# A change to a kernel

A Trainium2 kernel in raw Bass for eight cores. Each change is traced through the code before it is run; then its result is given, and at the end why.

## The inputs

From the reference program:

~~~python
D_MODEL = 1024
BATCH = 8
SEQ = 2048
DEPTH = 1
DEC_BATCH = 128
DEC_SEQ = 8
PAST_LEN = 16384
MIX_WIDTH = D_MODEL
RET_HEADS = 4
RET_DK = (MIX_WIDTH // 2) // RET_HEADS
RET_DV = RET_DK
RET_W = RET_HEADS * RET_DK
HG_HEADS = 4
HG_DK = (MIX_WIDTH - RET_W) // HG_HEADS
HG_DV = HG_DK
HG_W = HG_HEADS * HG_DK
IN_COLS = 4 * RET_W + 4 * HG_W
D_FF = 4 * D_MODEL
CHUNK = 64
ROPE_BASE = 10000.0
NORM_EPS = 1e-6
def setup_inputs(seed: int = 0) -> dict:
    key = jax.random.key(seed)
    ks = jax.random.split(key, 16)
    f32 = jnp.float32
    nrm = lambda k, shape, s: jax.random.normal(k, shape, f32) * s
    return {
        "x_prompt": nrm(ks[0], (BATCH, SEQ, D_MODEL), 1.0),
        "x_sample": nrm(ks[1], (DEC_BATCH, DEC_SEQ, D_MODEL), 1.0),
        "state_ret": nrm(ks[2], (DEPTH, DEC_BATCH, RET_HEADS, RET_DK, RET_DV), 0.3),
        "state_hgrn": nrm(ks[3], (DEPTH, DEC_BATCH, HG_HEADS, HG_DK, HG_DV), 0.3),
        "norm_mix_w": 1.0 + nrm(ks[4], (DEPTH, D_MODEL), 0.02),
        "w_in": nrm(ks[5], (DEPTH, D_MODEL, IN_COLS), D_MODEL ** -0.5),
        "ret_norm_w": 1.0 + nrm(ks[6], (DEPTH, RET_DV), 0.02),
        "hgrn_norm_w": 1.0 + nrm(ks[7], (DEPTH, HG_DV), 0.02),
        "lb_logits": nrm(ks[8], (DEPTH + 1, HG_W), 0.5),
        "w_out": nrm(ks[9], (DEPTH, MIX_WIDTH, D_MODEL), MIX_WIDTH ** -0.5),
        "norm_ffn_w": 1.0 + nrm(ks[10], (DEPTH, D_MODEL), 0.02),
        "w_up": nrm(ks[11], (DEPTH, D_MODEL, D_FF), D_MODEL ** -0.5),
        "w_down": nrm(ks[12], (DEPTH, D_FF, D_MODEL), D_FF ** -0.5),
        "final_norm_w": 1.0 + nrm(ks[13], (D_MODEL,), 0.02),
    }
~~~

## The kernel

This version passes the check below. Parts that the changes do not touch are left out, as marked.

~~~python
import numpy as np
import ml_dtypes
from contextlib import ExitStack
import concourse.bass as bass
import concourse.mybir as mybir
from concourse.bass_utils import run_bass_kernel_spmd
F32 = mybir.dt.float32
BF16 = mybir.dt.bfloat16
AF = mybir.ActivationFunctionType
ALU = mybir.AluOpType
AX = mybir.AxisListType
NCORES = 8
NT = 17
D = 1024
DFF = 4096
EPS = 1e-6
# ... lines 17 to 30 left out
class Places:
# ... lines 32 to 34 left out
    def __call__(self, name, shape, dtype):
        n = 4 if dtype == F32 else 2
        for s in shape:
            n *= s
        t = self.nc.alloc_sbuf_tensor_at(name, [128] + list(shape), dtype, offset=self.at)
# ... lines 40 to 42 left out
def bc_mid(ap2, n):
    return ap2.unsqueeze(1).broadcast_to([128, n, ap2.shape[1]])
def bc_last(ap2, n):
    return ap2.unsqueeze(2).broadcast_to([128, ap2.shape[1], n])
def heads(ap2):
    return ap2.rearrange("p (h d) -> p h d", h=4)
def build_nc():
    nc = bass.Bass("TRN2", target_bir_lowering=False)
    def din(name, shape, dt=F32):
        return nc.dram_tensor(name, list(shape), dt, kind="ExternalInput").ap()
    def dout(name, shape, dt=F32):
        return nc.dram_tensor(name, list(shape), dt, kind="ExternalOutput").ap()
    x = din("x", [NT, 128, D])
    sret = din("sret", [4, 2, 128, 8, 128])
    shg = din("shg", [4, 2, 128, 8, 128])
    w_in = din("w_in", [8, 128, 8, 512])
    w_out = din("w_out", [128, 4, ROW + GAP])
    w_up = din("w_up", [8, 128, 2, ROW + GAP])
    w_down = din("w_down", [8, 128, 2, ROW + GAP])
    nmixT_d = din("nmixT", [128, 8])
# ... lines 63 to 73 stand in the diff
    srp = dout("srp", [4, 128, 128])
    shp = dout("shp", [4, 128, 128])
    srs = dout("srs", [4, 2, 128, 8, 128])
    shs = dout("shs", [4, 2, 128, 8, 128])
    wu_s = nc.dram_tensor("wu_s", [8, 128, 8, 512], BF16, kind="Internal").ap()
    wd_s = nc.dram_tensor("wd_s", [8, 128, 4, 1024], BF16, kind="Internal").ap()
    wo_s = nc.dram_tensor("wo_s", [128, 8, 1024], BF16, kind="Internal").ap()
    with ExitStack() as ctx:
        A = Places(nc, SBUF_BASE)
# ... lines 83 to 92 stand in the diff
        homl = A("homl", [4], F32)
        lbh = A("lbh", [4], F32)
        ss1 = A("ss1", [2, 1], F32)
        ss2 = A("ss2", [2, 1], F32)
        ss3 = A("ss3", [2, 1], F32)
        ssl = A("ssl", [2], F32)
        epst = A("epst", [1], F32)
        nmixT = A("nmixT", [8], F32)
        rowm = A("rowm", [16], F32)
        at_S = A.at
        Sr = A("Sr", [4, 128], F32)
        Sh = A("Sh", [4, 128], F32)
        qkT = A("qkT", [8, 128], BF16)
        ATm = A("ATm", [4, 128], BF16)
        ATh = A("ATh", [4, 128], BF16)
        sqr = A("sqr", [512], BF16)
# ... lines 109 to 113 left out
        rsr = A("rsr", [512], F32)
# ... lines 115 to 129 left out
        rt = [A(f"rt{k}", [8, 64], F32) for k in range(4)]
        B3 = [A(f"B3_{k}", [512], F32) for k in range(2)]
        B4 = [A(f"B4_{k}", [512], F32) for k in range(2)]
        cs = [A(f"cs{k}", [2, 2, 64], F32) for k in range(2)]
# ... lines 134 to 151 left out
        assert A1.at <= at_ogT + 8 * NT * 128 * 2
# ... lines 153 to 182 left out
        ps = [ctx.enter_context(nc.psum_tensor(f"ps{k}", [128, 512], F32))[:, :] for k in range(8)]
        def PS4(k):
            return heads(ps[k])
        def PST(k):
            return ps[k].bitcast(BF16).rearrange("p (k t) -> p k t", k=8)
        RING = (0, 1, 2)
        T0, T1, RA, RU, RO = 3, 4, 5, 6, 7
        def sem(name):
            return ctx.enter_context(nc.semaphore(name))
        d_cst = sem("d_cst")
        d_x = [sem(f"d_x{k}") for k in range(2)]
        d_wf = [sem(f"d_wf{k}") for k in range(4)]
        v_win = sem("v_win")
        a_win = sem("a_win")
        d_cs = [sem(f"d_cs{k}") for k in range(2)]
        d_c0 = sem("d_c0")
        d_stu = sem("d_stu")
        d_sto = sem("d_sto")
        d_std = sem("d_std")
        a_lb = sem("a_lb")
        v_lb = sem("v_lb")
# ... lines 204 to 209 stand in the diff
        a_hT = sem("a_hT")
        p_cb = {cb: sem(f"p_cb{cb}") for cb in range(8)}
        a_tanh = sem("a_tanh")
        a_silq = sem("a_silq")
        a_gate = sem("a_gate")
        a_gateh = sem("a_gateh")
        v_rotq = sem("v_rotq")
        v_rotk = sem("v_rotk")
        v_vp = sem("v_vp")
        a_vph = sem("a_vph")
        v_f = sem("v_f")
        a_ln = sem("a_ln")
        v_scan = sem("v_scan")
# ... lines 223 to 251 left out
        p_ssr = sem("p_ssr")
        p_ssh = sem("p_ssh")
        a_lr = sem("a_lr")
# ... lines 255 to 263 left out
        p_sss = sem("p_sss")
        v_t1s = sem("v_t1s")
        a_ls = sem("a_ls")
# ... lines 267 to 291 left out
        p_ph = sem("p_ph")
        v_x1 = sem("v_x1")
        v_xh = sem("v_xh")
        a_ss2 = sem("a_ss2")
        v_h2 = sem("v_h2")
        p_h2T = sem("p_h2T")
        a_h2T = sem("a_h2T")
        p_up = sem("p_up")
        a_rl = sem("a_rl")
        g_aT = sem("g_aT")
        v_aT = sem("v_aT")
        p_q = sem("p_q")
        p_dn = sem("p_dn")
# ... lines 305 to 311 stand in the diff
        for s_ in range(2, 17):
            if s_ == 16:
                units = [(cb, 16) for cb in CB_ORDER]
            else:
                i_ = s_ // 2 * 2
                units = [(cb, i) for cb in ((3, 7) if s_ % 2 else (5, 4)) for i in (i_, i_ + 1)] + [(cb, s_) for cb in (0, 1, 2, 6)]
            STEP[s_] = units
            ORDER += units
        bank_of = {(i, cb): RING[k % 3] for k, (cb, i) in enumerate(ORDER)}
        last_use = {ORDER[k]: ORDER[k - 3] for k in range(3, len(ORDER))}
        first = [sum(len(b) for b in BLOCKS[:k]) for k in range(len(BLOCKS) + 1)]
        EARLY = 6
        OP_BANKS = [[RING[(len(ORDER) + 2 * l + half) % 3] for half in range(2)] for l in range(3)]
# ... lines 325 to 334 left out
        def _(sp):
            def load_consts(pairs, done):
                for dst, src in pairs:
                    sp.dma_start(out=dst, in_=src).then_inc(done, 16)
# ... lines 339 to 342 left out
            def load_win(n):
                if n >= 4:
                    done = [k for k in range(n - 3) if (k in CAST_ACT) == (n - 4 in CAST_ACT)]
                    sp.wait_ge(a_win if n - 4 in CAST_ACT else v_win, len(done))
                sp.dma_start(out=wf[n % 4], in_=w_in[LOAD_ORDER[n // 2], :, 4 * (n % 2):4 * (n % 2) + 4, :]).then_inc(d_wf[n % 4], 16)
            def load_cs(p):
                if p >= 2:
                    sp.wait_ge(v_rotk, 2 * p - 2)
                sp.dma_start(out=cs[p % 2], in_=cs_d[p]).then_inc(d_cs[p % 2], 16)
            load_consts(((ident, ident_d), (lbt, lbl_d), (nmixT, nmixT_d)), d_c0)
            load_x_mixer(0)
            load_win(0)
            load_x_mixer(1)
# ... lines 356 to 372 stand in the diff
                load_x_mixer(i)
                if i % 2 == 0:
                    load_cs(i // 2)
            sp.wait_ge(d_sto, 16)
            sp.wait_ge(p_cb[CB_ORDER[1]], NT)
            sp.dma_start(out=wout, in_=wo_s).then_inc(d_wo, 16)
            def load_state(u):
                h, half = u // 2 % 4, u % 2
                src = (sret, shg)[u // 8]
                if u >= 4:
                    sp.wait_ge(d_s1[u % 4], 16 * (u // 4))
                elif u == 3:
                    sp.wait_ge(d_st, 32)
# ... lines 386 to 419 left out
            sp.wait_ge(p_cb[CB_ORDER[3]], NT)
# ... lines 421 to 424 left out
            for n in range(NPIECE):
                if n < 4:
                    sp.wait_ge(p_cb[CB_ORDER[4 + n]], NT)
                elif n == 4:
                    sp.wait_ge(v_h, NT)
                elif n == 5:
                    sp.wait_ge(p_hT, NT)
                    sp.wait_ge(v_ktT, NT)
# ... lines 433 to 435 left out
                if n == 5:
                    sp.wait_ge(v_scan, NT)
# ... lines 438 to 460 left out
            sp.dma_start(out=y[NT - 1][:, 512:1024], in_=xl[:, 512:1024]).then_inc(d_y[(NB - 1) % 2][1], 16)
            sp.wait_ge(a_yh, 1)
            sp.dma_start(out=y[NT - 1][:, 0:512], in_=xl[:, 0:512]).then_inc(d_yl, 16)
# ... lines 464 to 471 left out
        def _(g):
            g.memset(epst, EPS).then_inc(g_init, 1)
# ... lines 474 to 476 left out
            g.memset(ones, 1.0).then_inc(g_init, 1)
# ... lines 478 to 480 left out
            g.memset(scanm[:, 0, :].rearrange("p (n t) -> p n t", t=64)[:, :, 0:1], 0.0).then_inc(g_scanm, 1)
            g.memset(scanm[:, 1, :].rearrange("p (n t) -> p n t", t=8)[:, :, 0:1], 0.0).then_inc(g_scanm, 1)
            def stage(n):
                if n < 8:
                    g.dma_start(out=wu_s[n].rearrange("p (a k) n -> p a (k n)", a=2), in_=w_up[n, :, :, 0:ROW]).then_inc(d_stu, 16)
                elif n == 8:
                    g.dma_start(out=wo_s.rearrange("p (a k) n -> p a (k n)", a=4), in_=w_out[:, :, 0:ROW]).then_inc(d_sto, 16)
                elif n < 17:
                    g.dma_start(out=wd_s[n - 9].rearrange("p (a f) n -> p a (f n)", a=2), in_=w_down[n - 9, :, :, 0:ROW]).then_inc(d_std, 16)
            def rotated(i, first, second, dst):
                rv = rt[first], rt[second]
                x_cos = rv[0].rearrange("p (h two) d -> p h two d", two=2)
                x_sin = rv[1].rearrange("p (h two) d -> p h two d", two=2)
# ... lines 494 to 499 stand in the diff
                    g.wait_ge(p_qk, i - 1)
                rotated(i, 0, 1, qrot[i % 2]).then_inc(g_qrot, 1)
            def rotated_k(i):
                g.wait_ge(v_rotk, i + 1)
                if i >= 2:
                    g.wait_ge(p_ur, i - 1)
                rotated(i, 2, 3, ktm[i % 2]).then_inc(g_ktm, 1)
            def decayed_ret(j):
                g.wait_ge(v_Sr, j + 1)
                g.tensor_tensor(out=Sr, in0=Sr, in1=bc_last(gtab[:, 0, 1, :], 128), op=ALU.mult).then_inc(g_Sr, 1)
            def decayed_hg(j, c):
                g.wait_ge(v_Sh, 2 * j + c + 1)
                last = lastP[j // 2 % 2][:, :, j % 2, c:c + 1]
                g.tensor_tensor(out=Sh, in0=Sh, in1=last.broadcast_to([128, 4, 128]), op=ALU.mult).then_inc(g_Sh, 1)
            def normed_ret(j):
                g.wait_ge(v_t1r, j + 1)
                g.wait_ge(a_rr, j + 1)
                g.tensor_tensor(out=ogT[:, j, 0:4, :], in0=heads(t1r), in1=heads(rsr),
                                op=ALU.mult).then_inc(g_ogr, 1)
            def normed_hg(j):
                g.wait_ge(v_t1h, j + 1)
# ... lines 521 to 531 stand in the diff
            for s in range(2, 18):
                j = s - 2
                decayed_ret(j)
                decayed_hg(j, 0)
                if s < NT:
                    rotated_q(s)
                normed_ret(j)
                if s < NT:
# ... lines 540 to 545 stand in the diff
                h = 2 * (s % 2)
                g.wait_ge(v_t1s, s + 1)
                g.wait_ge(a_rs, s + 1)
                g.tensor_tensor(out=ogT[:, NT - 1, 4 * (s // 2) + h:4 * (s // 2) + h + 2, :], in0=heads(t1r)[:, 0:2, :],
                                in1=heads(rsr)[:, 0:2, :], op=ALU.mult).then_inc(g_ogs, 1)
            def expanded(u, k):
                h, s0 = u // 2 % 4, 8 * (u % 2) + 4 * k
                src = vp[0] if u < 8 else vph[0]
                if u >= 2:
                    g.wait_ge(p_us, 2 * (u - 2) + k + 1)
                else:
                    g.wait_ge(g_ogr, 16)
                    g.wait_ge(g_ogh, 16)
                if u >= 4 and u % 4 == 0:
                    g.wait_ge(g_ogs, u // 4)
                g.tensor_tensor(out=Vexp[u % 2][:, 4 * k:4 * k + 4, :], in0=bc_last(rowm[:, s0:s0 + 4], 128),
                                in1=bc_mid(src[:, h, :], 4), op=ALU.mult).then_inc(g_vx, 1)
            for b in range(NB):
# ... lines 564 to 568 left out
                for f in range(1, 32, 2):
# ... lines 570 to 576 left out
                    g.tensor_tensor(out=aT[:, f, 0:n], in0=rl[m % 4][:, 0:n], in1=rl[m % 4][:, 0:n],
                                    op=ALU.mult).then_inc(g_aT, 1)
# ... lines 579 to 583 left out
        def _(pe):
            def proj(cb, i):
                bank = bank_of[i, cb]
                n = CB_ORDER.index(cb)
                if i == 0:
                    m = 2 * LOAD_ORDER.index(cb) + 2
# ... lines 590 to 593 left out
                if cb == 5:
                    pe.wait_ge(a_hT, min(i // 2 * 2 + 2, NT))
                if (cb, i) in last_use:
                    cb0, i0 = last_use[cb, i]
                    pe.wait_ge(FREE[cb0], i0 + 1)
                if cb in (3, 4, 5, 7) and i < 16:
                    for k in range(2):
                        h = 2 * (i % 2) + k
                        for kc in range(8):
                            mm = pe.matmul(ps[bank][:, 256 * k:256 * k + 256].rearrange("p (i t) -> p i t", i=2),
                                           lhsT=win[n][:, kc, h * 128:(h + 1) * 128], rhs=hT[:, i // 2 * 2:i // 2 * 2 + 2, kc, :],
                                           start=kc == 0, stop=kc == 7)
                elif cb in (3, 4, 5, 7):
                    for h in range(4):
                        for kc in range(8):
                            mm = pe.matmul(PS4(bank)[:, h, :], lhsT=win[n][:, kc, h * 128:(h + 1) * 128], rhs=hT[:, i, kc, :],
                                           start=kc == 0, stop=kc == 7)
                else:
                    for kc in range(8):
                        mm = pe.matmul(ps[bank], lhsT=hT[:, i, kc, :], rhs=win[n][:, kc, :],
                                       start=kc == 0, stop=kc == 7)
                mm.then_inc(p_cb[cb], 1)
# ... lines 616 to 624 left out
            def qk_transposes(j):
                pe.wait_ge(g_qrot, j + 1)
                pe.wait_ge(g_ktm, j + 1)
                pe.wait_ge(a_hT, min(j + 4, NT))
# ... lines 629 to 633 left out
            def kt_transposes(j):
# ... lines 635 to 637 left out
                for h in range(4):
                    mm = pe.transpose(out=PST(T1)[:, h, :], in_=k_of(j, h), identity=ident)
# ... lines 640 to 677 left out
                r = slice(64 * c, 64 * c + 64)
                for h in range(4):
                    mm = pe.matmul(PS4(RU)[:, h, :], lhsT=ktmh[r, h, :], rhs=vph[j % 2][r, h, :], start=True, stop=True)
                mm.then_inc((p_u1, p_u2)[c], 1)
            def out_hg(j):
                pe.wait_ge(v_ATh, j + 1)
                pe.wait_ge(v_t1r, j + 1)
                pe.wait_ge(a_Sbh, 2 * j + 1)
                for h in range(4):
                    pe.matmul(PS4(RO)[:, h, :], lhsT=vph[j % 2][:, h, :], rhs=ATh[:, h, :], start=True, stop=False)
                    pe.matmul(PS4(RO)[:, h, 0:64], lhsT=Sbh[1][:, h, :], rhs=q_of(j, h)[:, 0:64], start=False, stop=False)
                    mm = pe.matmul(PS4(RO)[:, h, 64:128], lhsT=Sbh[0][:, h, :], rhs=q_of(j, h)[:, 64:128], start=False, stop=True)
                mm.then_inc(p_oh, 1)
# ... lines 691 to 699 stand in the diff
                pe.matmul(ps[T1], lhsT=ones, rhs=sqh, start=True, stop=True).then_inc(p_ssh, 1)
            pe.wait_ge(d_c0, 16 * 3)
            pe.wait_ge(g_init, 6)
            h_transposes(0)
            h_transposes(1)
            for cb, i in ORDER[0:16]:
                proj(cb, i)
                if (cb, i) == (6, 1):
                    h_transposes(2)
                elif (cb, i) == (3, 1):
                    h_transposes(3)
            for s in range(2, 17):
                j = s - 2
# ... lines 713 to 725 left out
                if 2 < s < NT - 2:
# ... lines 727 to 738 left out
            def first_out_proj(l, half):
# ... lines 740 to 749 left out
                for mc in range(8):
                    mm = pe.matmul(ps[OP_BANKS[l][half]], lhsT=ogT[:, l, mc, :],
                                   rhs=wout[:, mc, half * 512:(half + 1) * 512], start=mc == 0, stop=mc == 7)
                mm.then_inc(p_pm if half else p_ph, 1)
            def out_proj(b, l):
                i = BLOCKS[b][l]
                t = first[b] + l
                if i == NT - 1:
                    pe.wait_ge(g_ogs, 4)
                for half in range(2):
                    bank = 6 + half
                    if l == 0 and half == 0:
# ... lines 762 to 764 left out
                        else:
                            pe.wait_ge(v_t1s, SAMPLE.index(b - 1) + 1)
                            pe.wait_ge(a_ls, SAMPLE.index(b - 1) + 1)
# ... lines 768 to 771 left out
                    for mc in range(8):
                        mm = pe.matmul(ps[bank], lhsT=ogT[:, i, mc, :],
# ... lines 774 to 801 left out
                for s in range(8):
                    t0 = 8 * (8 * half + s)
                    mm = pe.matmul(O[:, t0:t0 + 8], lhsT=S0b[u % 2][:, s, :], rhs=qs[:, t0:t0 + 8],
                                   start=False, stop=half == 1 and s == 7)
                mm.then_inc(p_os, 1)
            def sample_update(u, k):
                h = u // 2 % 4
                pe.wait_ge(g_vx, 2 * u + k + 1)
                if u % 4 or k:
                    pe.wait_ge(v_us, 2 * u + k)
                pe.matmul(ps[7], lhsT=(ktm[0] if u < 8 else ktmh)[:, h, :], rhs=Vexp[u % 2][:, 4 * k:4 * k + 4, :],
                          start=True, stop=True).then_inc(p_us, 1)
            def sample_sums(s):
# ... lines 815 to 824 stand in the diff
                    pe.wait_ge(v_x1, first[1])
                    pe.wait_ge(a_h2T, 2)
                elif c0 == 0 and f >= 3:
                    pe.wait_ge((v_qkT, v_ktmh, v_ATh)[f - 3], NT)
                elif c0 and f == 0:
                    pe.wait_ge(a_h2T, 3)
                if f == 4:
                    pe.wait_ge(d_w[1], 16)
                for kc in range(8):
                    mm = pe.matmul(ps[up_bank(0, f)][:, c0:c1], lhsT=wup[f // 4][:, kc, (f % 4) * 128:(f % 4 + 1) * 128],
                                   rhs=h2T[:, kc, c0:c1], start=kc == 0, stop=kc == 7)
                if c0:
                    mm.then_inc(p_up, 1)
            def up(b):
                n = 128 * len(BLOCKS[b])
                for cb in range(8):
                    w = 16 * b + cb
                    pe.wait_ge(d_w[w % NR], 16 * (w // NR + 1))
                    if b in SAMPLE:
                        u = 4 * SAMPLE.index(b) + cb // 2
                        if cb == 0:
                            pe.wait_ge(v_x1, first[b + 1])
                            pe.wait_ge(a_h2T, first[b + 1])
                        if cb % 2 == 0:
                            sample_out(u)
                    for f in range(4 * cb, 4 * cb + 4):
                        if b == 0 and f < EARLY:
                            continue
                        bank = up_bank(b, f)
# ... lines 854 to 856 left out
                        elif b >= 1 and bank < 2 * len(BLOCKS[b - 1]):
                            pe.wait_ge(v_x2, first[b - 1] + bank // 2 + 1)
# ... lines 859 to 861 left out
                        for kc in range(8):
                            mm = pe.matmul(ps[bank][:, 0:n], lhsT=wup[w % NR][:, kc, (f % 4) * 128:(f % 4 + 1) * 128],
# ... lines 864 to 867 left out
            def down_last():
                b = NB - 1
                for q in range(8):
# ... lines 871 to 874 left out
                    for l in range(2):
# ... lines 876 to 880 left out
                        for f in range(4):
                            for half in range(2):
                                mm = pe.matmul(ps[2 * l + half], lhsT=aT[:, 4 * q + f, l * 128:(l + 1) * 128],
# ... lines 884 to 886 left out
                for half in range(2):
                    for q in range(5, 8):
                        w = 16 * b + 8 + q
                        for f in range(4):
                            mm = pe.matmul(ps[2 + half], lhsT=aT[:, 4 * q + f, 128:256],
                                           rhs=wdn[w % NR][:, f, half * 512:(half + 1) * 512], start=False, stop=q == 7 and f == 3)
                    mm.then_inc(p_dn if half else p_dh, 1)
            def down(b):
                nl = len(BLOCKS[b])
                for q in range(8):
# ... lines 897 to 900 left out
                    for l in range(nl):
# ... lines 902 to 904 left out
                        for f in range(4):
                            for half in range(2):
                                mm = pe.matmul(ps[2 * l + half], lhsT=aT[:, 4 * q + f, l * 128:(l + 1) * 128],
# ... lines 908 to 960 left out
        def _(v):
# ... lines 962 to 964 left out
            v.tensor_scalar(out=homl, in0=lb, scalar1=-0.25, scalar2=0.25, op0=ALU.mult, op1=ALU.add).then_inc(v_lb, 1)
            v.tensor_scalar(out=lbh, in0=lb, scalar1=0.25, scalar2=0.75, op0=ALU.mult, op1=ALU.add).then_inc(v_lb, 1)
            v.wait_ge(g_init, 6)
            def normed(i):
# ... lines 969 to 971 left out
                v.tensor_scalar(out=hbf[i % 2], in0=xt[i % 2], scalar1=ss1[:, i % 2, :], scalar2=None,
                                op0=ALU.mult).then_inc(v_h, 1)
            def cast_win(n):
                v.wait_ge(d_wf[n % 4], 16 * (n // 4 + 1))
                for k in range(4):
                    kc = 4 * (n % 2) + k
                    op = v.tensor_scalar(out=win[CB_ORDER.index(LOAD_ORDER[n // 2])][:, kc, :], in0=wf[n % 4][:, k, :],
                                         scalar1=nmixT[:, kc:kc + 1], scalar2=None, op0=ALU.mult)
# ... lines 980 to 985 left out
            def copy_ktmh(j):
# ... lines 987 to 989 left out
                v.tensor_copy(out=ktmh, in_=PST(T1)[:, 0:4, :]).then_inc(v_ktmh, 1)
            def mask_ret(j):
                v.wait_ge(p_Ar, j + 1)
                mk = 0 if j < 16 else 2
                v.tensor_tensor(out=ATm, in0=PS4(RA), in1=bc_mid(masks[:, mk, :], 4), op=ALU.mult).then_inc(v_ATm, 1)
            def mask_hg(j):
# ... lines 996 to 999 left out
                v.tensor_tensor(out=ATh, in0=PS4(RA), in1=bc_mid(masks[:, mk, :], 4), op=ALU.mult).then_inc(v_ATh, 1)
# ... lines 1001 to 1013 left out
            def gated_ret(j):
                v.wait_ge(a_sqr, j + 1)
                v.wait_ge(a_gate, j // 2 * 2 + 2)
                if j >= 1:
                    v.wait_ge(g_ogr, j)
                v.scalar_tensor_tensor(out=heads(t1r), in0=PS4(RO), scalar=nwT[:, 0:1], in1=gateP[j // 2 % 2][:, :, j % 2, :],
                                       op0=ALU.mult, op1=ALU.mult).then_inc(v_t1r, 1)
            def gated_hg(j):
                v.wait_ge(a_sqh, j + 1)
                v.wait_ge(a_gateh, j // 2 * 2 + 2)
                if j >= 1:
                    v.wait_ge(g_ogh, j)
                v.scalar_tensor_tensor(out=heads(t1h), in0=PS4(RO), scalar=nwT[:, 1:2], in1=gatehP[j // 2 % 2][:, :, j % 2, :],
                                       op0=ALU.mult, op1=ALU.mult).then_inc(v_t1h, 1)
            def rotary(i, cb):
                bank = bank_of[i, cb]
                r0 = 0 if cb == 0 else 2
# ... lines 1031 to 1042 stand in the diff
                for k in range(4 if i == 16 else 2):
                    h = k if i == 16 else 2 * (i % 2) + k
                    c = slice(128 * k, 128 * k + 128) if i == 16 else slice(256 * k, 256 * k + 256)
                    op = v.tensor_scalar(out=b1[:, c], in0=b1[:, c], scalar1=homl[:, h:h + 1],
                                         scalar2=lbh[:, h:h + 1], op0=ALU.mult, op1=ALU.add)
                op.then_inc(v_f, 1)
            def scan(i):
                v.wait_ge(a_ln, i + 1)
                if i >= 2:
                    v.wait_ge(v_ktT, i - 1)
                    v.wait_ge(a_e2, i - 1)
                v.tensor_tensor_scan(out=B3[i % 2], data0=scanm[:, 0 if i < 16 else 1, :], data1=B2[i % 2], initial=0.0,
                                     op0=ALU.mult, op1=ALU.add).then_inc(v_scan, 1)
            def kt_qt(i):
# ... lines 1057 to 1059 left out
                v.scalar_tensor_tensor(out=ktT.rearrange("p h t -> p (h t)") if i == 16 else half_heads(ktP, i), in0=B1[i % 2],
                                       scalar=-1.0, in1=B3[i % 2], op0=ALU.add, op1=ALU.mult).then_inc(v_ktT, 1)
# ... lines 1062 to 1064 left out
                v.scalar_tensor_tensor(out=qtT[0].rearrange("p h t -> p (h t)") if i == 16 else half_heads(qtP, i), in0=B4[i % 2],
                                       scalar=SCALE, in1=B2[i % 2], op0=ALU.mult, op1=ALU.mult).then_inc(v_qtT, 1)
            def values_ret(i):
# ... lines 1068 to 1070 left out
                v.tensor_tensor(out=vp[i % 2], in0=PS4(bank_of[i, 2]), in1=bc_last(gtab[:, 0 if i < 16 else 1, 0, :], 128),
                                op=ALU.mult).then_inc(v_vp, 1)
# ... lines 1073 to 1095 left out
            v.wait_ge(d_gt, 16)
# ... lines 1097 to 1102 left out
            v.wait_ge(d_cst, 16 * NCST)
            for s in range(2, 17):
# ... lines 1105 to 1133 left out
                if s + 3 < NT:
                    normed(s + 3)
            def gated_sample(s):
# ... lines 1137 to 1139 left out
                v.wait_ge(a_gate if s < 2 else a_gateh, NT)
                v.scalar_tensor_tensor(out=t1r[:, 0:256], in0=ps[6][:, 128 * h:128 * h + 256],
                                       scalar=nwT[:, s // 2:s // 2 + 1], in1=(gate if s < 2 else gateh)[0][:, 128 * h:128 * h + 256],
                                       op0=ALU.mult, op1=ALU.mult).then_inc(v_t1s, 1)
            def sample_states(u, k):
# ... lines 1145 to 1150 left out
                if u >= 8 and k == 1:
                    v.wait_ge(v_us, 2 * u + 2)
                    evec = heads(B2[0])[:, h, :].rearrange("p (j e) -> p j e", e=8)[:, 8 * half:8 * half + 8, 7]
                    v.tensor_tensor(out=S0f[u % 4], in0=S0f[u % 4], in1=bc_last(evec, 128), op=ALU.mult).then_inc(v_s1, 1)
            def residual(b, l):
# ... lines 1156 to 1160 left out
                for half in range(2):
# ... lines 1162 to 1166 left out
                    op = v.tensor_tensor(out=xh, in0=xh, in1=ps[OP_BANKS[l][half] if b == 0 else 6 + half], op=ALU.add)
# ... lines 1168 to 1170 left out
            def normed_residual(b, l):
# ... lines 1172 to 1175 left out
                v.scalar_tensor_tensor(out=h2[t % 2], in0=Xb[b % 2][:, l, :], scalar=ss2[:, t % 2, :], in1=nffn,
                                       op0=ALU.mult, op1=ALU.mult).then_inc(v_h2, 1)
            def squared_relu(b, f):
# ... lines 1179 to 1186 left out
                v.tensor_tensor(out=aT[:, f, 0:n], in0=rl[m % 4][:, 0:n], in1=rl[m % 4][:, 0:n],
                                op=ALU.mult).then_inc(v_aT, 1)
            def result(b, l):
# ... lines 1190 to 1192 left out
                for half in range(2):
                    xh = xb[:, half * 512:(half + 1) * 512]
                    op = v.tensor_tensor(out=xh, in0=xh, in1=ps[2 * l + half], op=ALU.add)
                op.then_inc(v_x2, 1)
            def normed_result(b, l):
# ... lines 1198 to 1200 left out
                v.scalar_tensor_tensor(out=xb, in0=xb, scalar=ss3[:, t % 2, :], in1=nfin,
                                       op0=ALU.mult, op1=ALU.mult).then_inc(v_y, 1)
            def normed_result_half(b, l, half):
# ... lines 1204 to 1207 left out
                op = v.scalar_tensor_tensor(out=xh, in0=xh, scalar=ss3[:, t % 2, :], in1=nfin[:, 512 * half:512 * half + 512],
                                            op0=ALU.mult, op1=ALU.mult)
# ... lines 1210 to 1264 left out
            v.tensor_tensor(out=xl[:, 0:512], in0=xl[:, 0:512], in1=ps[2], op=ALU.add).then_inc(v_xl, 1)
            normed_result(NB - 1, 0)
            v.wait_ge(a_sl, 1)
            v.tensor_scalar(out=ssl[:, 0:1], in0=ssl[:, 0:1], scalar1=1.0 / D, scalar2=EPS, op0=ALU.mult, op1=ALU.add).then_inc(v_sl, 1)
# ... lines 1269 to 1271 left out
            v.tensor_tensor(out=yl[:, 0:512], in0=xl[:, 0:512], in1=nfin[:, 0:512], op=ALU.mult).then_inc(v_yl, 1)
            v.wait_ge(p_dn, NT)
            v.tensor_tensor(out=xl[:, 512:1024], in0=xl[:, 512:1024], in1=ps[3], op=ALU.add).then_inc(v_x2, 1)
            v.wait_ge(v_x2, NT)
            v.tensor_tensor(out=yl[:, 512:1024], in0=xl[:, 512:1024], in1=nfin[:, 512:1024], op=ALU.mult).then_inc(v_yl, 1)
            v.wait_ge(v_yl, 2)
            v.wait_ge(a_sl, 4)
            v.tensor_scalar(out=xl[:, 512:1024], in0=yl[:, 512:1024], scalar1=ssl[:, 1:2], scalar2=None, op0=ALU.mult).then_inc(v_yh, 1)
        @block.scalar
        def _(a):
            cnt = [0]
            def rstd(ss, n, done):
                cnt[0] += 1
                a.activation(out=ss, in_=ss, func=AF.Ln, scale=1.0 / n, bias=epst[:, 0:1]).then_inc(a_c, 1)
                a.wait_ge(a_c, cnt[0])
                a.activation(out=ss, in_=ss, func=AF.Exp, scale=-0.5).then_inc(done, 1)
# ... lines 1288 to 1299 left out
            def cast_win(n):
                a.wait_ge(d_wf[n % 4], 16 * (n // 4 + 1))
                for k in range(4):
                    kc = 4 * (n % 2) + k
                    op = a.activation(out=win[CB_ORDER.index(LOAD_ORDER[n // 2])][:, kc, :], in_=wf[n % 4][:, k, :], func=AF.Copy,
                                      scale=nmixT[:, kc:kc + 1])
                op.then_inc(a_win, 1)
            def tanh_f(i):
# ... lines 1308 to 1310 left out
                a.activation(out=B1[i % 2], in_=ps[bank_of[i, 5]], func=AF.Tanh, scale=0.5).then_inc(a_tanh, 1)
            def silu_q(i):
# ... lines 1313 to 1315 left out
                a.activation(out=B4[i % 2], in_=ps[bank_of[i, 4]], func=AF.Silu).then_inc(a_silq, 1)
            def silu_g(i):
# ... lines 1318 to 1320 left out
                a.activation(out=gate[0] if i == 16 else half_heads(gateP, i), in_=ps[bank_of[i, 3]], func=AF.Silu).then_inc(a_gate, 1)
            def silu_gh(i):
# ... lines 1323 to 1325 left out
                a.activation(out=gateh[0] if i == 16 else half_heads(gatehP, i), in_=ps[bank_of[i, 7]], func=AF.Silu).then_inc(a_gateh, 1)
            def log_f(i):
# ... lines 1328 to 1330 left out
                a.activation(out=B2[i % 2], in_=B1[i % 2], func=AF.Ln).then_inc(a_ln, 1)
            def exp_f(i):
# ... lines 1333 to 1340 left out
                a.activation(out=B3[i % 2], in_=B3[i % 2], func=AF.Exp, scale=-1.0).then_inc(a_e2, 1)
# ... lines 1342 to 1345 left out
                    a.wait_ge(p_u2, i - 1)
                a.activation(out=vph[i % 2], in_=PS4(bank_of[i, 6]), func=AF.Copy).then_inc(a_vph, 1)
            def square_ret(j):
                a.wait_ge(p_or if j < 16 else p_os, j + 1 if j < 16 else 8)
                if j >= 1:
                    a.wait_ge(p_ssr, j)
                a.activation(out=sqr, in_=ps[RO if j < 16 else 6], func=AF.Square).then_inc(a_sqr, 1)
            def square_hg(j):
                a.wait_ge(p_oh if j < 16 else p_os, j + 1 if j < 16 else 16)
                if j >= 1:
                    a.wait_ge(p_ssh, j)
                a.activation(out=sqh, in_=ps[RO if j < 16 else 6], func=AF.Square).then_inc(a_sqh, 1)
            def rstd_ret(j):
# ... lines 1359 to 1365 stand in the diff
                a.wait_ge(p_ssh, j + 1)
                if j >= 1:
                    a.wait_ge(g_ogh, j)
                a.activation(out=rsh, in_=ps[T1 if j < 16 else 7], func=AF.Ln, scale=1.0 / 128, bias=epst[:, 0:1]).then_inc(a_lh, 1)
                a.wait_ge(a_lh, j + 1)
                a.activation(out=rsh, in_=rsh, func=AF.Exp, scale=-0.5).then_inc(a_rh, 1)
            def cast_ret(j):
                a.wait_ge(g_Sr, j + 1)
                a.wait_ge(p_or, j + 1)
                a.activation(out=Sbr, in_=Sr, func=AF.Copy).then_inc(a_Sbr, 1)
            def cast_hg(j, c):
                a.wait_ge(g_Sh, 2 * j + c + 1)
                if c == 1:
# ... lines 1379 to 1384 left out
            a.activation(out=lb, in_=lb, func=AF.Tanh, scale=0.5).then_inc(a_lb, 1)
# ... lines 1386 to 1418 left out
            for s in range(2, 17):
# ... lines 1420 to 1448 left out
                if 2 < s < NT - 2:
# ... lines 1450 to 1456 left out
                if s + 3 < NT:
# ... lines 1458 to 1463 left out
            def sample_cast(u):
                a.wait_ge(d_s0[u % 4], 16 * (u // 4 + 1))
                if u >= 2:
                    a.wait_ge(p_os, u - 1)
                else:
                    a.wait_ge(g_ogr, 16)
                    a.wait_ge(g_ogh, 16)
                if u >= 4 and u % 4 == 0:
                    a.wait_ge(g_ogs, u // 4)
                a.activation(out=S0b[u % 2], in_=S0f[u % 4], func=AF.Copy).then_inc(a_s0b, 1)
            def square_sample(s):
                h = 2 * (s % 2)
                a.wait_ge(p_os, 4 * s + 4)
# ... lines 1477 to 1486 stand in the diff
                a.wait_ge(v_us, 2 * u + 2)
                a.activation(out=S0f[u % 4], in_=S0f[u % 4], func=AF.Copy, scale=GAM[u // 2] ** 8).then_inc(a_s1, 1)
            def norm2(b, l):
                t = first[b] + l
                a.wait_ge(v_x1, t + 1)
                if t >= 2:
                    a.wait_ge(p_h2T, t - 1)
                    a.wait_ge(v_h2, t - 1)
                cnt[0] += 1
                a.activation(out=h2[t % 2], in_=Xb[b % 2][:, l, :], func=AF.Square, accum_out=ss2[:, t % 2, :]).then_inc(a_c, 1)
                a.wait_ge(a_c, cnt[0])
                rstd(ss2[:, t % 2, :], D, a_ss2)
            def copy_h2T(b, l):
# ... lines 1500 to 1504 left out
            def relu(b, f):
# ... lines 1506 to 1510 left out
                a.activation(out=rl[m % 4][:, 0:n], in_=ps[up_bank(b, f)][:, 0:n], func=AF.Relu).then_inc(a_rl, 1)
# ... lines 1512 to 1569 left out
            a.wait_ge(v_x2, NT)
# ... lines 1571 to 1573 left out
            a.activation(out=ssl[:, 1:2], in_=ssl[:, 1:2], func=AF.Ln, scale=1.0 / D, bias=ssl[:, 0:1]).then_inc(a_sl, 1)
            a.wait_ge(a_sl, 3)
            a.activation(out=ssl[:, 1:2], in_=ssl[:, 1:2], func=AF.Exp, scale=-0.5).then_inc(a_sl, 1)
            a.wait_ge(a_sl, 4)
            a.wait_ge(v_yl, 1)
            a.activation(out=xl[:, 0:512], in_=yl[:, 0:512], func=AF.Copy, scale=ssl[:, 1:2]).then_inc(a_yh, 1)
    return nc
def _consts():
    f32 = np.float32
    half = 64
    inv_freq = (f32(10000.0) ** (-(np.arange(half, dtype=f32)) / f32(half))).astype(f32)
    pos = np.zeros((128, NT), dtype=f32)
    for i in range(16):
        pos[:, i] = i * 128 + np.arange(128)
    pos[:, 16] = 16384 + (np.arange(128) % 8)
    ang = (pos[:, :, None] * inv_freq[None, None, :]).astype(f32)
# ... lines 1590 to 1603 stand in the diff
    t = p[None, :]
    masks = np.zeros((128, 4, 128), dtype=f32)
    masks[:, 0, :] = (s <= t)
    masks[:, 1, :] = -1.0 * ((s <= t) & (s // 64 == t // 64))
    masks[:, 2, :] = (s <= t) & (s // 8 == t // 8)
    masks[:, 3, :] = -masks[:, 2, :]
    rowm = np.zeros((128, 16), dtype=f32)
    for j in range(16):
        rowm[8 * j:8 * j + 8, j] = 1.0
    bf = ml_dtypes.bfloat16
    return {
# ... lines 1615 to 1621 stand in the diff
_NC_CACHE = {}
def kernel(x_prompt, x_sample, state_ret, state_hgrn, norm_mix_w, w_in, ret_norm_w, hgrn_norm_w,
           lb_logits, w_out, norm_ffn_w, w_up, w_down, final_norm_w):
    f32 = np.float32
    asf = lambda a: np.ascontiguousarray(np.asarray(a, dtype=f32))
    x_prompt, x_sample = asf(x_prompt), asf(x_sample)
    state_ret, state_hgrn = asf(state_ret), asf(state_hgrn)
    if "nc" not in _NC_CACHE:
        _NC_CACHE["nc"] = build_nc()
    nc = _NC_CACHE["nc"]
    cst = _consts()
    apart = lambda w, a: np.ascontiguousarray(np.pad(w.reshape(w.shape[:-2] + (a, ROW)), [(0, 0)] * (w.ndim - 1) + [(0, GAP)]))
    bc = lambda v, n: np.ascontiguousarray(np.broadcast_to(asf(v).reshape(1, -1), (128, n)))
    shared = {
        "w_in": np.ascontiguousarray(asf(w_in)[0].reshape(8, 128, 8, 512).transpose(2, 1, 0, 3)),
        "w_out": apart(asf(w_out)[0].reshape(8, 128, D).transpose(1, 0, 2), 4),
        "w_up": apart(asf(w_up)[0].reshape(8, 128, 8, 512).transpose(2, 1, 0, 3), 2),
        "w_down": apart(asf(w_down)[0].reshape(8, 4, 128, D).transpose(0, 2, 1, 3), 2),
        "nmixT": np.ascontiguousarray(asf(norm_mix_w)[0].reshape(8, 128).T),
        "nffn": bc(norm_ffn_w[0], D), "nfin": bc(final_norm_w, D),
        "nwT": np.ascontiguousarray(np.stack([asf(ret_norm_w)[0], asf(hgrn_norm_w)[0]], axis=1)),
        "lbl": np.ascontiguousarray(asf(lb_logits).reshape(2, 4, 128).transpose(2, 0, 1)),
    }
    shared.update(cst)
    halves = lambda s: np.ascontiguousarray(s.reshape(2, 8, 4, 128, 128).transpose(2, 0, 3, 1, 4))
    joined = lambda s: s.transpose(1, 3, 0, 2, 4).reshape(16, 4, 128, 128)
    in_maps = []
    for c in range(NCORES):
        xc = np.concatenate([x_prompt[c], x_sample[16 * c:16 * c + 16].reshape(128, D)], axis=0).reshape(NT, 128, D)
        m = dict(shared)
        m["x"] = np.ascontiguousarray(xc)
# ... lines 1653 to 1657 left out
    yall = np.stack([r["y"].reshape(NT * 128, D) for r in rs], axis=0)
    y_prompt = np.ascontiguousarray(yall[:, :2048, :])
    y_sample = np.ascontiguousarray(yall[:, 2048:, :].reshape(128, 8, D))
    ret_p = np.stack([r["srp"] for r in rs], axis=0)[None]
    hg_p = np.stack([r["shp"] for r in rs], axis=0)[None]
    ret_s = np.concatenate([joined(r["srs"]) for r in rs], axis=0)[None]
    hg_s = np.concatenate([joined(r["shs"]) for r in rs], axis=0)[None]
    return (y_prompt.astype(f32), y_sample.astype(f32), ret_p.astype(f32), hg_p.astype(f32),
            ret_s.astype(f32), hg_s.astype(f32))
~~~

## The check

Each version is built for the chip and then run in the instruction-level simulator with its race detector on. The run must end, and the outputs must be finite and agree with the reference within bounds. A version can fail by a data race, a semaphore race, a deadlock, NaN or inf, wrong values, a read of memory that it has not written, or a refusal by the build. The simulator fills memory that was never written with NaN and refuses most reads of bytes that still belong to an earlier tile.

## Change 1, to the kernel above

~~~diff
--- before.py
+++ after.py
@@ -63,11 +63,10 @@
     nffn_d = din("nffn", [128, D])
     nfin_d = din("nfin", [128, D])
     nwT_d = din("nwT", [128, 2])
-    epsr_d = din("epsr", [2, 2, 512], BF16)
     lbl_d = din("lbl", [128, 2, 4])
     ident_d = din("ident", [128, 128], BF16)
     cs_d = din("cs", [9, 128, 2, 2, 64])
-    gtab_d = din("gtab", [128, 2, 2, 4])
+    gtab_d = din("gtab", [128, 2, 3, 4])
     masks_d = din("masks", [128, 4, 128], BF16)
     rowm_d = din("rowm", [128, 16])
     y = dout("y", [NT, 128, D])
@@ -83,10 +82,10 @@
         at_ogT = A.at
         ogT = A("ogT", [NT, 8, 128], BF16)
         ident = A("ident", [128], BF16)
-        gtab = A("gtab", [2, 2, 4], F32)
+        gtab = A("gtab", [2, 3, 4], F32)
         masks = A("masks", [4, 128], BF16)
         nwT = A("nwT", [2], F32)
-        epsr = A("epsr", [2, 512], BF16)
+        qtab = A("qtab", [2, 4, 64], F32)
         ones = A("ones", [128], BF16)
         lbt = A("lbt", [2, 4], F32)
         lb = A("lb", [4], F32)
@@ -204,6 +203,7 @@
         g_init = sem("g_init")
         g_scanm = sem("g_scanm")
         d_gt = sem("d_gt")
+        g_qtab = sem("g_qtab")
         a_ss1 = sem("a_ss1")
         v_h = sem("v_h")
         p_hT = sem("p_hT")
@@ -305,7 +305,7 @@
         v_x2 = sem("v_x2")
         a_ss3 = sem("a_ss3")
         v_y = sem("v_y")
-        NCST = 4
+        NCST = 3
         FREE = {5: a_tanh, 4: a_silq, 3: a_gate, 7: a_gateh, 0: v_rotq, 1: v_rotk, 2: v_vp, 6: a_vph}
         ORDER = [(cb, i) for cb in LOAD_ORDER for i in range(2)]
         STEP = {}
@@ -356,17 +356,17 @@
             for n in range(1, 6):
                 load_win(n)
             load_cs(0)
+            load_consts(((gtab, gtab_d),), d_gt)
             for n in range(6, 10):
                 load_win(n)
             load_x_mixer(2)
-            load_consts(((gtab, gtab_d),), d_gt)
             for n in range(10, 13):
                 load_win(n)
             load_x_mixer(3)
             for n in range(13, 16):
                 load_win(n)
             load_x_mixer(4)
-            load_consts(((nwT, nwT_d), (masks, masks_d), (epsr[0:2], epsr_d), (rowm, rowm_d)), d_cst)
+            load_consts(((nwT, nwT_d), (masks, masks_d), (rowm, rowm_d)), d_cst)
             load_cs(1)
             load_cs(2)
             for i in range(5, NT):
@@ -494,6 +494,15 @@
                 dv = dst.rearrange("p h (two d) -> p h two d", two=2)
                 g.tensor_tensor(out=dv[:, :, 0, :], in0=x_cos[:, :, 0, :], in1=x_sin[:, :, 1, :], op=ALU.subtract)
                 return g.tensor_tensor(out=dv[:, :, 1, :], in0=x_sin[:, :, 0, :], in1=x_cos[:, :, 1, :], op=ALU.add)
+            def decayed_cs(i):
+                if i == 0:
+                    g.wait_ge(d_gt, 16)
+                g.wait_ge(d_cs[i // 2 % 2], 16 * (i // 4 + 1))
+                if i >= 1:
+                    g.wait_ge(v_rotq, i)
+                tab = cs[i // 2 % 2][:, :, i % 2, :].unsqueeze(2).broadcast_to([128, 2, 4, 64])
+                pw = gtab[:, 0 if i < 16 else 1, 2, :].unsqueeze(1).unsqueeze(3).broadcast_to([128, 2, 4, 64])
+                g.tensor_tensor(out=qtab, in0=tab, in1=pw, op=ALU.mult).then_inc(g_qtab, 1)
             def rotated_q(i):
                 g.wait_ge(v_rotq, i + 1)
                 if i >= 2:
@@ -521,11 +530,13 @@
                 g.wait_ge(a_rh, j + 1)
                 g.tensor_tensor(out=ogT[:, j, 4:8, :], in0=heads(t1h), in1=heads(rsh),
                                 op=ALU.mult).then_inc(g_ogh, 1)
+            decayed_cs(0)
             rotated_q(0)
+            decayed_cs(1)
             rotated_q(1)
             rotated_k(0)
             rotated_k(1)
-            g.wait_ge(d_gt, 16)
+            decayed_cs(2)
             g.wait_ge(d_cst, 16 * NCST)
             g.wait_ge(v_win, 16 - len(CAST_ACT))
             g.wait_ge(a_win, len(CAST_ACT))
@@ -540,6 +551,8 @@
                     rotated_k(s)
                 decayed_hg(j, 1)
                 normed_hg(j)
+                if s + 1 < NT:
+                    decayed_cs(s + 1)
                 stage(2 * j)
                 stage(2 * j + 1)
             def normed_sample(s):
@@ -691,9 +704,7 @@
             def sums_ret(j):
                 pe.wait_ge(a_sqr, j + 1)
                 pe.wait_ge(v_ktmh, j + 1)
-                pe.matmul(ps[T1], lhsT=ones, rhs=sqr, start=True, stop=False)
-                pe.matmul(ps[T1], lhsT=ones[0:2, :], rhs=epsr[0:2, 0 if j < 16 else 1, :],
-                          start=False, stop=True).then_inc(p_ssr, 1)
+                pe.matmul(ps[T1], lhsT=ones, rhs=sqr, start=True, stop=True).then_inc(p_ssr, 1)
             def sums_hg(j):
                 pe.wait_ge(a_sqh, j + 1)
                 pe.wait_ge(a_lr, j + 1)
@@ -815,10 +826,7 @@
                 pe.wait_ge(v_us, 8 * s + 8)
                 pe.wait_ge(a_sqs, s + 1)
                 sq = (sqr if s < 2 else sqh)[:, 0:256]
-                mm = pe.matmul(ps[7][:, 0:256], lhsT=ones, rhs=sq, start=True, stop=s >= 2)
-                if s < 2:
-                    mm = pe.matmul(ps[7][:, 0:256], lhsT=ones[0:2, :], rhs=epsr[0:2, 1, 256 * s:256 * s + 256], start=False, stop=True)
-                mm.then_inc(p_sss, 1)
+                pe.matmul(ps[7][:, 0:256], lhsT=ones, rhs=sq, start=True, stop=True).then_inc(p_sss, 1)
             def up_begin(f, c0, c1):
                 if c0 == 0 and f == 0:
                     pe.wait_ge(d_w[0], 16)
@@ -1031,12 +1039,20 @@
                 v.wait_ge(p_cb[cb], i + 1)
                 if i >= 1:
                     v.wait_ge(g_qrot if cb == 0 else g_ktm, i)
+                if cb == 0:
+                    v.wait_ge(g_qtab, i + 1)
+                    pv = ps[bank].rearrange("p (h two d) -> p h two d", h=4, two=2)
+                    for k in range(2):
+                        op = v.tensor_tensor(out=rt[k].rearrange("p (h two) d -> p h two d", two=2), in0=pv,
+                                             in1=qtab[:, k].unsqueeze(2).broadcast_to([128, 4, 2, 64]), op=ALU.mult)
+                    op.then_inc(v_rotq, 1)
+                    return
                 v.wait_ge(d_cs[i // 2 % 2], 16 * (i // 4 + 1))
                 tab = cs[i // 2 % 2]
                 pv = ps[bank].rearrange("p (h d) -> p h d", h=8)
                 v.tensor_tensor(out=rt[r0], in0=pv, in1=bc_mid(tab[:, 0, i % 2, :], 8), op=ALU.mult)
                 v.tensor_tensor(out=rt[r0 + 1], in0=pv, in1=bc_mid(tab[:, 1, i % 2, :], 8),
-                                op=ALU.mult).then_inc(v_rotq if cb == 0 else v_rotk, 1)
+                                op=ALU.mult).then_inc(v_rotk, 1)
             def decay(i):
                 v.wait_ge(a_tanh, i + 1)
                 b1 = B1[i % 2]
@@ -1359,7 +1375,7 @@
                 a.wait_ge(p_ssr, j + 1)
                 if j >= 1:
                     a.wait_ge(g_ogr, j)
-                a.activation(out=rsr, in_=ps[T1 if j < 16 else 7], func=AF.Ln, scale=1.0 / 128).then_inc(a_lr, 1)
+                a.activation(out=rsr, in_=ps[T1 if j < 16 else 7], func=AF.Ln, scale=1.0 / 128, bias=epst[:, 0:1]).then_inc(a_lr, 1)
                 a.wait_ge(a_lr, j + 1)
                 a.activation(out=rsr, in_=rsr, func=AF.Exp, scale=-0.5).then_inc(a_rr, 1)
             def rstd_hg(j):
@@ -1477,10 +1493,7 @@
                 a.activation(out=(sqr if s < 2 else sqh)[:, 0:256], in_=ps[6][:, 128 * h:128 * h + 256], func=AF.Square).then_inc(a_sqs, 1)
             def rstd_sample(s):
                 a.wait_ge(p_sss, s + 1)
-                if s < 2:
-                    a.activation(out=rsr[:, 0:256], in_=ps[7][:, 0:256], func=AF.Ln, scale=1.0 / 128.0).then_inc(a_ls, 1)
-                else:
-                    a.activation(out=rsr[:, 0:256], in_=ps[7][:, 0:256], func=AF.Ln, scale=1.0 / 128.0, bias=epst).then_inc(a_ls, 1)
+                a.activation(out=rsr[:, 0:256], in_=ps[7][:, 0:256], func=AF.Ln, scale=1.0 / 128.0, bias=epst).then_inc(a_ls, 1)
                 a.wait_ge(a_ls, s + 1)
                 a.activation(out=rsr[:, 0:256], in_=rsr[:, 0:256], func=AF.Exp, scale=-0.5).then_inc(a_rs, 1)
             def sample_decay(u):
@@ -1590,14 +1603,11 @@
     cs = np.stack([np.cos(ang).astype(f32), np.sin(ang).astype(f32)], axis=1)
     gam = np.array(GAM, dtype=np.float64)
     lg = np.log(gam)
-    gtab = np.zeros((128, 2, 2, 4), dtype=f32)
-    epsr = np.zeros((2, 2, 512), dtype=ml_dtypes.bfloat16)
+    gtab = np.zeros((128, 2, 3, 4), dtype=f32)
     p = np.arange(128)
     for kind, j in ((0, p), (1, p % 8)):
         gtab[:, kind, 0, :] = np.exp(-(j[:, None] + 1) * lg[None, :]) * SCALE
-        e = (128 * EPS * np.exp(-2 * (j[None, :] + 1) * lg[:, None])).reshape(512)
-        epsr[0, kind] = e.astype(ml_dtypes.bfloat16)
-        epsr[1, kind] = (e - epsr[0, kind].astype(np.float64)).astype(ml_dtypes.bfloat16)
+        gtab[:, kind, 2, :] = np.exp((j[:, None] + 1) * lg[None, :])
     gtab[:, 0, 1, :] = np.exp(128 * lg)[None, :]
     gtab[:, 1, 1, :] = np.exp(8 * lg)[None, :]
     s = p[:, None]
@@ -1615,7 +1625,6 @@
         "ident": np.eye(128, dtype=f32).astype(bf),
         "cs": np.ascontiguousarray(np.pad(cs, ((0, 0), (0, 0), (0, 1), (0, 0))).reshape(128, 2, 9, 2, 64).transpose(2, 0, 1, 3, 4)),
         "gtab": gtab,
-        "epsr": epsr,
         "masks": masks.astype(bf),
         "rowm": rowm,
     }
~~~

### Trace

Step 1. Hunks in order.
- Inputs: `epsr_d` goes; `gtab_d` becomes [128,2,3,4].
- SBUF: `gtab` [2,3,4]; `epsr` is replaced by `qtab` [2,4,64] F32.
- New semaphore `g_qtab`; `NCST` 4 to 3.
- SP queue: the gtab load moves ahead of `load_win(6)`; the epsr load goes.
- GpSimd: new `decayed_cs(i)` reads `cs` and `gtab`, writes `qtab`; called for 0, 1, 2, then `s + 1` at the end of step s; the standalone `d_gt` wait goes.
- PE: `sums_ret` (bank T1) and the sample sums (bank 7) lose the eps matmul.
- Vector: `rotary` with cb 0 reads `qtab` instead of `cs`.
- ScalarE: `rstd_ret` and `rstd_sample` take `epst` as bias.
- Host: gtab row 2 is gamma^(j+1); epsr disappears.

Step 2. Space and names. `epsr` took 2·512·2 = 2048 bytes per partition; `qtab` takes 2·4·64·4 = 2048. `gtab` goes from 64 to 96 bytes. Growth is 32 bytes before any rounding in the unprinted allocator lines. `qtab` stands before `at_S`, where `epsr` stood. Every printed use of `epsr` is removed, host dictionary included, so no input is left without a tensor.

Step 3. Constants. SP now queues three loads on `d_cst` (nwT, masks, rowm), 48 in total. Vector and GpSimd wait for `16 * NCST` = 48. gtab increments `d_gt` once. Does GpSimd still see gtab before `decayed_ret`? `decayed_cs(0)` has `if i == 0: g.wait_ge(d_gt, 16)`, earlier on the same queue than every gtab read. Vector keeps `v.wait_ge(d_gt, 16)` for its own reads.

Step 4. Operand shapes in `decayed_cs`. `cs[..][:, :, i % 2, :]` is [128,2,64]; unsqueezed at 2 and broadcast it is [128,2,4,64]. `gtab[:, kind, 2, :]` is [128,4], then [128,1,4,1], then the same shape. The output `qtab` is [128,2,4,64]. That is a partition dim and three free dims, all SBUF, none of it PSUM, which the Trainium skill forbids to GpSimd. In `rotary`, `pv`, the rt view and `qtab[:, k].unsqueeze(2)` broadcast are all [128,4,2,64]; only one input is in PSUM, the limit the PSUM page of the Trainium skill gives for VectorE. Legal on the shapes.

Step 5. Who orders the writes and reads of `qtab`? Write i: `g.wait_ge(v_rotq, i)` for i ≥ 1. Read i: `v.wait_ge(g_qtab, i + 1)`. First trips: write 0 gives g_qtab 1; rotary(0,0) reads and gives v_rotq 1; write 1 waits v_rotq 1; rotary(1,0) waits g_qtab 2. Middle: write 9 waits v_rotq 9, that is tiles 0 to 8 read. Last: write 16, at s=15, waits 16. Only the second multiply carries the increment, but the first precedes it on VectorE's queue, which the skill calls strict FIFO. The single buffer is thus protected both ways. Each semaphore has one incrementing engine.

Step 6. Does `load_cs` overwrite `cs` under the new GpSimd reader? `load_cs(p)` waits `v_rotk, 2 * p - 2`, so rotary(2p−3, 1) is done; the buffer belonged to pair p−2, tiles 2p−4 and 2p−3. GpSimd's reads of those end with g_qtab 2p−2, which rotary(2p−3, 0) waits for. If Vector runs cb 0 before cb 1 for a tile, the chain from the read to the load is closed. The calls are among omitted lines. The old rotary for cb 0 also read `cs` while the reload watched only `v_rotk`; that version could be race-free only with q before k, and the step order `(0, 1, 2, 6)` lists cb 0 first. For p=2: v_rotk 2, tiles 0 and 1; GpSimd's reads 0 and 1 precede both.

Step 7. Waits on `d_cs`. Tile i uses buffer i//2%2 at count 16·(i//4+1). Tile 2: buffer 1, 16. Tile 9: pair 4, buffer 0, third load, 48. Tile 16: pair 8, fifth load of buffer 0, 80. The counts match the loads of pairs 0, 2, 4, 6, 8.

Step 8. Deadlock at the start? `decayed_cs(0)` needs gtab and `cs` pair 0, both on SP before `load_win(6)`. `load_win(4)` and `load_win(5)` wait for casts of pieces 0 and 1, which need no GpSimd rotation in the printed lines. `rotated_q(0)` waits v_rotq 1, then `decayed_cs(1)` waits the same value, then v_rotq 2 follows. `decayed_cs(2)` waits d_cs[1] = 16, from `load_cs(1)`, which has no wait and is next after the d_cst loads; GpSimd waited for those at this place anyway. Its v_rotq 2 is already met by `rotated_q(1)`.

Step 9. Deadlock in the loop? A new edge exists: rotary(s+1, 0) now needs `decayed_cs(s+1)`, which follows `normed_hg(s-2)` in GpSimd's step s. That needs v_t1h s−1 and a_rh s−1, work for j = s−2. At s=8 rotary(9,0) needs tile 6's HGRN result. If the other engines finish tile j within step j+2, as GpSimd's own sequence does, the edge points backward. PE, Vector and ScalarE loop bodies are omitted, so a tail postponed behind proj(6, s+1) cannot be excluded by sight. From the other side, `load_cs` for tile s+1 = 2p needs v_rotk 2p−2, tile s−2, two tiles back, so no loop arises there. At s=16 `s + 1 < NT` is false and tile 17 is not touched.

Step 10. Do the numbers agree? Values carry SCALE·gamma^-(s+1) from gtab row 0. Before, q was unscaled and epsr divided eps by gamma^(2(t+1)), which an RMS norm makes equivalent. Now q carries gamma^(t+1), so scores become gamma^(t−s), the state term gains gamma^(t+1), and plain EPS is right: Ln(sum/128 + EPS). Scaling cos and sin scales the rotated q linearly. Only cb 0 changes, so k and the states Sr stay as they were. Tile 16 uses kind 1 with p % 8, matching the sample path's eps that it replaces. The smallest factor, gamma^128, is a relative scaling in bf16 and fits its exponent.

Step 11. PSUM. `sums_ret` and the sample sums are now one matmul with start and stop true, and p_ssr and p_sss still rise once per call, on that matmul. No wait went with the removed matmuls in the printed lines. `epst` is memset under g_init and is already the bias of the HGRN path's activation.

Step 12. Weighing. No printed access is unordered, the counts balance and the arithmetic is equivalent. The riskiest new access is GpSimd's read of `cs` against its reload, closed by `v.wait_ge(g_qtab, i + 1)` ahead of v_rotk. The remaining exposure is the new edge of step 9 through unprinted loop bodies, a possible deadlock. The forecast is that the version should pass.

Verdict before the run: it passes the check (chance of passing: 82 in 100).

### Result

The version passed the check. It also gave the right result on a Trainium2 chip.

## Why change 1 passed

A near version deadlocked:

~~~text
DeadlockException: Deadlock detected!
simulate(): machine quiescent with 5 timeline(s) still parked — deadlock:
  Core 0: DVE waits for PL, PL waits for SP, SP waits for DVE.
  Core 0: DVE is stuck at I-8649 (EventSemaphore, just before kernel.py:1053): g_ktm (Sem149) is 0 and must be >= 1. PL I-619 (TensorTensor, kernel.py:496) would add 1, but comes 5 instructions after I-614, where PL is stuck; 16 more instructions would add to it.
  Core 0: PL is stuck at I-614 (EventSemaphore, just before kernel.py:505): d_cs1 (Sem110) is 0 and must be >= 16. SP I-205 (DMACopy, kernel.py:351) would add 16, but comes 5 instructions after I-200, where SP is stuck; 3 more instructions would add to it.
[cut]
~~~

From that version to this one:

~~~diff
--- before.py
+++ after.py
@@ -535,7 +535,7 @@
             decayed_cs(1)
             rotated_q(1)
-            decayed_cs(2)
             rotated_k(0)
             rotated_k(1)
+            decayed_cs(2)
             g.wait_ge(d_cst, 16 * NCST)
             g.wait_ge(v_win, 16 - len(CAST_ACT))
~~~

The place that could most easily have broken is the start-up order on GpSimd: where `decayed_cs(2)` stands relative to `rotated_k(0)` and `rotated_k(1)`.

`decayed_cs(2)` waits for 16 on the second `d_cs` semaphore, whose first 16 comes from `load_cs(1)`. SP issues that load late, after `load_x_mixer(4)` and the three `d_cst` loads. The near version put `decayed_cs(2)` before both `rotated_k` calls, and its message shows the ring:
- DVE waits for `g_ktm` >= 1. This is the `else` arm of `v.wait_ge(g_qrot if cb == 0 else g_ktm, i)` in `rotary`, at i = 1.
- PL I-619, which would add it, comes 5 instructions after I-614, where PL waits for `d_cs1` >= 16.
- SP I-205 would supply that, 5 after I-200, where SP waits for DVE. The awaited semaphore is cut; five places back fits a wait in `load_x_mixer(4)` (likely).

In this version `rotated_k(0)` and `rotated_k(1)` come first, so `g_ktm` reaches 1, DVE passes its second k rotation, SP moves on, and `load_cs(1)` is issued. `decayed_cs(2)` then stands where GpSimd already waits for the `d_cst` loads, which precede `load_cs(1)` on SP. The rule comes from the code and the message: a queue stopped at a wait issues nothing behind it.

The trace in hindsight. The forecast was right. Step 8 decided it: `load_cs(1)` has no wait of its own, directly follows the `d_cst` loads, and "GpSimd waited for those at this place anyway". It did not name the `g_ktm` edge that makes the place after `rotated_k` necessary, and step 12 called the `cs` reload the riskiest access instead. Steps 6 and 9 rested on left-out loop bodies: the q-before-k order, and the new edge from GpSimd's step s to the q rotation of tile s + 1. The passing run settles both doubts for the simulator, and the right result on the chip agrees.

To carry over. When a wait for a late load is added to an in-order queue, list the increments queued behind it and check that the loading queue does not depend, through another engine, on any of them before it issues that load.
